# A change to a kernel

A Trainium2 kernel in Tile. Each change is traced through the code before it is run; then its result is given, and at the end why.

## The inputs

From the reference program:

~~~python
D_MODEL = 1024
BATCH = 1
SEQ = 256
DEPTH = 2
CHUNK = 64
QBLOCK = 64
N_EVEN = (DEPTH + 1) // 2
N_ODD = DEPTH // 2
A_HEADS = 8
A_HEAD_DIM = 64
A_WIDTH = A_HEADS * A_HEAD_DIM
IDX_HEADS = 16
IDX_DIM = 64
TOPK_MAX = 256
REL_BUCKETS = 32
REL_MAX_DIST = 128
B_GROUPS = 8
B_GROUP_DIM = 64
B_WIDTH = B_GROUPS * B_GROUP_DIM
B_CHUNK = 128
C_HEADS = 8
C_KEY_DIM = 128
C_VAL_DIM = 128
C_WIDTH = C_HEADS * C_VAL_DIM
D_FF = 2816
CONV_WIDTH = 3
EPS = 1e-6
AB_SPLITS = (A_WIDTH, A_WIDTH, A_WIDTH, IDX_HEADS * IDX_DIM, IDX_DIM, IDX_HEADS, B_WIDTH, B_WIDTH)
AB_IN = sum(AB_SPLITS)
C_SPLITS = (C_HEADS * C_KEY_DIM, C_HEADS * C_KEY_DIM, C_WIDTH, C_WIDTH)
C_IN = sum(C_SPLITS)
F32 = jnp.float32
DEPTH_2 = 1
DELTA_HEAD_DIM = 128
DELTA_WIDTH = D_MODEL // 2
N_DELTA_HEADS = DELTA_WIDTH // DELTA_HEAD_DIM
SHORT_CONV = 5
POOL_WINDOWS = (2, 4, 8, 16)
N_POOL_GROUPS = len(POOL_WINDOWS)
POOL_WIDTH = D_MODEL - DELTA_WIDTH
POOL_GROUP_DIM = POOL_WIDTH // N_POOL_GROUPS
def setup_inputs(seed=0):
    out = dict(first_inputs(seed))
    for name, value in second_inputs(seed + 1).items():
        if name != "x":
            out[name + "_2"] = value
    return out
def setup_inputs(seed=0):
    import zlib
    import numpy as np
    out = dict(_drawn_inputs(seed))
    spreads = {}
    factors = {'ab_b_s': 4.099,
     'norm_mix_w_2': 3.061,
     'head_norm_w_2': 6.738,
     'pool_scale_2': 3.982,
     'norm_ffn_w_2': 4.169,
     'norm_final_w_2': 2.833}
    for name, (base, spread) in spreads.items():
        noise = np.random.default_rng([zlib.crc32(name.encode()), seed]).standard_normal(out[name].shape)
        drawn = base * np.exp(spread * noise) if base else spread * noise
        out[name] = __import__('jax').numpy.asarray(drawn.astype(out[name].dtype))
    for name, factor in factors.items():
        out[name] = (out[name] * factor).astype(out[name].dtype)
    return out
~~~

## The kernel

This version passes the check below. Parts that the changes do not touch are left out, as marked.

~~~python
from contextlib import ExitStack
import numpy as np
import concourse.bass as bass
import concourse.tile as tile
from concourse import mybir
F32 = mybir.dt.float32
F32R = mybir.dt.float32r
U8 = mybir.dt.uint8
AF = mybir.ActivationFunctionType
OP = mybir.AluOpType
AX = mybir.AxisListType
PSUM = bass.MemoryType.PSUM
DRAM = bass.MemoryType.DRAM
D = 1024
S = 256
# ... lines 16 to 21 left out
CAP = 32
def constants():
# ... lines 24 to 49 left out
    rows = np.concatenate([np.concatenate(inv), (t % 64 != 0).astype(np.float32), np.arange(CAP) + 1.0]).astype(np.float32)[None, :]
    return {"c_base": base, "c_levels": levels, "c_onehot": onehot, "c_rows": rows}
class Kernel:
# ... lines 53 to 79 left out
    def gains(self):
        I = self.I
        rows = (I["mix_norm"][0:1, :], I["ffn_norm"][0:1, :], I["mix_norm"][1:2, :], I["ffn_norm"][1:2, :],
                I["final_norm"].rearrange("(a b) -> a b", a=1), I["norm_mix_w_2"], I["norm_ffn_w_2"],
                I["norm_final_w_2"].rearrange("(a b) -> a b", a=1))
        while len(self.gain_rows) < min(self.gain_at + 2, len(rows)):
            g = self.gain.tile([128, D], F32, name="gain")
            self.load(g, self.row_bc(rows[len(self.gain_rows)], D))
# ... lines 88 to 92 left out
    def plan(self):
        I, u = self.I, []
        def cols(w2, c0, n):
            for m0 in range(0, n, 2):
                m1 = min(2, n - m0)
                b = self.blk(w2, 0, 8, c0 + m0 * 128, m1 * 128)
                u.extend((b, 0, 8, m * 128, m * 128 + 128) for m in range(m1))
        def rows(w2, c0, order=(0, 2, 4, 6)):
            for k0 in order[::2]:
                b = self.blk(w2, k0, 4, c0, 512)
                u.extend((b, k, k + 2, 0, 512) for k in (0, 2))
        def ffn(l):
            wu, wd = I["ffn_w_up"][l], I["ffn_w_down"][l]
            pend = None
            for j0 in range(0, NJ, 2):
                va, vb = self.blk(wu, 0, 8, j0 * 128, 256), self.blk(wu, 0, 8, DFF + j0 * 128, 256)
                vd = self.blk(wd, j0, 2, 0, D)
                for jj in range(2):
                    u.extend((b, 0, 8, jj * 128, jj * 128 + 128) for b in (va, vb))
                    if pend:
                        u.append(pend)
                    pend = (vd, jj, jj + 1, 0, D)
            u.append(pend)
        w = I["ab_w_in"][0]
        cols(w, 2560, 1)
        for c in (1536, 2048, 0, 512):
            cols(w, c, 4)
        for c in (1024, 3152, 2640):
            rows(w, c)
        for c, k in ((0, 0), (1, 0), (0, 4), (1, 4)):
# ... lines 123 to 132 stand in the diff
        w = I["w_in_2"][0]
        cols(w, 2048, 1)
        for c in (512, 2064, 1024, 0):
            cols(w, c, 4)
        rows(w, 1536)
        for c, k in ((0, 4), (1, 4), (0, 0), (1, 0)):
            rows(I["w_out_2"][0], c * 512, (k, k + 2))
        self.units, self.pos, self.ready = u, 0, []
    def prepare(self):
        b, k0, k1, c0, c1 = self.units[self.pos + len(self.ready)]
        nc = self.nc
        if "v" not in b:
            self.fetch(b)
        v = b["v"][:, k0:k1, c0:c1]
        h = self.spl.tile([128, 1024], F32R, name="wh")
        l = self.spl.tile([128, 1024], F32R, name="wl")
        hv = h.rearrange("p (k c) -> p k c", k=k1 - k0)
        lv = l.rearrange("p (k c) -> p k c", k=k1 - k0)
        nc.scalar.copy(hv, v)
        self.low.tensor_tensor(lv, v, hv.bitcast(F32), op=OP.subtract)
        self.ready.append((hv, lv))
# ... lines 154 to 169 left out
    def split_x(self, h, l, src):
        self.nc.scalar.copy(h, src)
        self.nc.vector.tensor_tensor(l, src, h.bitcast(F32), op=OP.subtract)
    def xT(self):
        return self.chunks(self.xtp, "xT", 8)
    @staticmethod
# ... lines 176 to 184 left out
    def formA(self, ps, x, k0, first, last):
        wh, wl = self.take(2, 512)
        xh, xl = x
        for u in range(2):
            k = k0 + u
            for t in range(2):
# ... lines 191 to 194 left out
                self.nc.tensor.matmul(ps[t], b, wh[:, u, :], start=False, stop=last and u == 1)
# ... lines 196 to 200 left out
    def formA_steps(self, x, done, order=(0, 2, 4, 6)):
        ps = []
        def step(i):
            if i == 0:
                ps.extend([self.acc(), self.acc()])
            self.formA(ps, x, order[i], i == 0, i == 3)
            if i == 3:
                done(ps)
        return [lambda i=i: step(i) for i in range(4)]
    def transposes(self, parts, ident=None):
        p = self.tp()
        for i, a in enumerate(parts):
            n, m = a.shape[0], a.shape[1]
            self.nc.tensor.transpose(p[:m, i * 128:i * 128 + n], a, (ident or self.ident)[:n, :n])
        return p
# ... lines 216 to 220 left out
    def norm(self, h, g, dst, junk=None):
        nc = self.nc
        r = []
        for t in range(2):
            ss = self.sm.tile([128, 1], F32, name="ss")
            nc.scalar.activation((junk or dst)[t], h[:, t, :], AF.Square, accum_out=ss)
            r.append(self.rstd(ss, 1.0 / D, 1))
# ... lines 228 to 232 left out
    def normT(self, h, g):
        xn = [self.spl.tile([128, D], F32, name="xn", bufs=2) for _ in range(2)]
        return self.turned(xn, self.norm(h, g, xn))
    def turned(self, xn, halves):
        xh, xl = self.xT()
        late = []
        def low():
            a, b, p = late.pop(0)
            self.nc.vector.tensor_tensor(b, p, a.bitcast(F32), op=OP.subtract)
        for t, q in halves:
            p = self.transposes([xn[t][:, (4 * q + j) * 128:(4 * q + j + 1) * 128] for j in range(4)])
# ... lines 244 to 254 left out
            hs = self.h[:, t, c * 512:(c + 1) * 512]
            self.nc.vector.tensor_tensor(hs, hs, ps[t], op=OP.add)
    def out_steps(self, y, segs):
        ps, seen, out = {}, {}, []
        def step(c, k0, i, last):
            if c not in ps:
                ps[c] = [self.acc(), self.acc()]
            self.formA(ps[c], y[k0], i, c not in seen, last)
            seen[c] = True
            if last:
                self.add_h(c, ps[c])
        for n, (c, k0) in enumerate(segs):
            final = all(a != c for a, _ in segs[n + 1:])
            for i in (0, 2):
# ... lines 269 to 282 stand in the diff
            f()
            for g, *a in side.get(i, ()):
                g(*a)
    def setup(self):
        nc, I, per = self.nc, self.I, self.per
        self.h = per.tile([128, 2, D], F32, name="h")
        for t in range(2):
            self.load(self.h[:, t, :], I["x"][0, t * 128:(t + 1) * 128, :])
        base = per.tile([128, 256], F32, name="base")
        self.load(base, I["c_base"][:, :256])
        self.ident, self.flip = base[:, :128], base[:, 128:]
        self.gain_rows, self.gain_at = [], 0
        self.mhalf = per.tile([128, 32], F32, name="mhalf")
        nc.gpsimd.memset(self.mhalf, -0.5)
    def params(self, pool):
        nc, I, per = self.nc, self.I, self.per
        stage = pool.tile([128, 16, 128], F32, name="yb")[:44]
        rows = lambda a: a.rearrange("(a b) -> a b", b=128)
        for l in range(2):
            self.param(stage[:, 4 * l:4 * l + 3, :], I["ffn_conv_w"][l].rearrange("i (a b) -> a i b", b=128))
            self.param(stage[:, 4 * l + 3, :], rows(I["ffn_conv_b"][l]))
        self.param(stage[:12, 8:13, :], I["conv_w_2"][0].rearrange("i (a b) -> a i b", b=128))
        self.param(stage[:4, 13, :], rows(I["pool_scale_2"][0]))
# ... lines 306 to 312 left out
        for i, n in enumerate(("fwd", "bwd")):
# ... lines 314 to 321 left out
        four = lambda p: p.rearrange("p (a c) -> p a c", a=4)
        def conv(l):
            p = self.transposes([stage[:, 4 * l + i, :] for i in range(4)])
            nc.scalar.copy(self.cw[l], four(p)[:, :, :44])
        def first():
            p = self.transposes([stage[:12, 8 + i, :] for i in range(4)])
            nc.vector.tensor_copy(self.cw2[:, 0:4, :], four(p)[:, :, :12])
# ... lines 329 to 349 left out
    def mixer_ab(self):
        nc, I, sm = self.nc, self.I, self.sm
        with ExitStack() as st:
            sp = st.enter_context(self.tc.tile_pool(name="s1", bufs=1))
            wk = st.enter_context(self.tc.tile_pool(name="s1w", bufs=2))
# ... lines 355 to 418 left out
            def pairs(dst, scale=1.0):
                hold = []
                def step(m):
                    if m % 2 == 0:
                        hold.append(self.mm())
                    p = hold[-1]
                    self.formB(p[:, (m % 2) * S:(m % 2 + 1) * S], x)
                    if m % 2 == 1:
                        nc.scalar.activation(dst[:, m - 1:m + 1, :], p.rearrange("p (a c) -> p a c", a=2), AF.Copy,
                                             scale=scale)
                return [lambda m=m: step(m) for m in range(dst.shape[1])]
            iqT = b8()
            side = [lambda: None, index_keys, lambda: None, index_keys_turned]
            side += [lambda i=i: bias_part(i) for i in range(4)] + [lambda i=i: spatial(i) for i in range(3)]
            self.weave(pairs(iqT), side)
# ... lines 434 to 436 left out
            def scores(t, h0, per):
# ... lines 438 to 445 left out
                for e in range(2):
                    rl = wk.tile([128, 512], F32, name="rl")
# ... lines 448 to 457 left out
            def select(t, rounds):
# ... lines 459 to 463 left out
                if rounds[-1] == 7:
                    nc.vector.tensor_scalar(score[t], score[t], GONE, NEG, op0=OP.not_equal, op1=OP.mult)
                    nc.gpsimd.tensor_tensor(bp[t], bias[:, :, S - W:], score[t][:, None, :].to_broadcast([128, 8, W]),
# ... lines 467 to 523 left out
            gv = self.spl.tile([128, D], F32, name="xn", bufs=2).rearrange("p (t c) -> p t c", t=2)
            gu = self.spl.tile([128, D], F32, name="xn", bufs=2).rearrange("p (t c) -> p t c", t=2)
            def gv_done(ps):
                rr = []
                for t in range(2):
                    nc.scalar.activation(gv[:, t, :], ps[t], AF.Gelu_apprx_tanh)
                    ss = sm.tile([128, 1], F32, name="ss")
                    sqj = wk.tile([128, 512], F32, name="rl")
# ... lines 532 to 562 left out
            main = pairs(qT, 0.125) + pairs(kT) + self.formA_steps(x, v_done)
            main += self.formA_steps(x, held.append) + self.formA_steps(x, held.append)
            self.along(main, {
# ... lines 566 to 574 left out
            out = self.out_steps({0: ya, 4: yb}, ((0, 0), (1, 0), (0, 4), (1, 4)))
            self.weave(out[:4], [lambda: None, lambda: mix(0), lambda: mix(1), gated])
# ... lines 577 to 580 left out
    def ffn(self, l):
        nc, I, sm = self.nc, self.I, self.sm
        wu, wd = I["ffn_w_up"][l], I["ffn_w_down"][l]
        with ExitStack() as st:
            wk = st.enter_context(self.tc.tile_pool(name=f"fw{l}", bufs=3))
# ... lines 586 to 595 left out
            def low(yy):
                gh = wk.tile([128, S], F32R, name="gh")
                gl = wk.tile([128, S], F32R, name="gl")
                self.split_x(gh, gl, yy[:, 0, :])
                return gh, gl
            def down(j, gg):
                wh, wl = [a[:, 0, :].rearrange("p (c n) -> p c n", c=2) for a in self.take(1, D)]
# ... lines 603 to 611 left out
            for j in range(NJ + 1):
# ... lines 613 to 617 left out
                if j < NJ:
                    yy = wk.tile([128, 2, S], F32, name="yy")
# ... lines 620 to 633 left out
    def mixer_c(self):
        nc, I, sm = self.nc, self.I, self.sm
        with ExitStack() as st:
            sp = st.enter_context(self.tc.tile_pool(name="s3", bufs=1))
            wk = st.enter_context(self.tc.tile_pool(name="s3w", bufs=2))
# ... lines 639 to 646 left out
            nc.vector.tensor_tensor(lb, lb, lm[:, None, :].to_broadcast([128, 2, 8]), op=OP.subtract)
# ... lines 648 to 650 left out
            nc.vector.tensor_tensor(lb, lb, lm[:, None, :].to_broadcast([128, 2, 8]), op=OP.mult)
            nc.vector.tensor_tensor(lm, lb[:, 0], lb[:, 1], op=OP.add)
            nc.vector.tensor_tensor(lb[:, 0], lm, lb[:, 0], op=OP.subtract)
            ca = sm.tile([128, 2, 8], F32, name="ca", bufs=1)
            nc.vector.tensor_scalar(ca[:, 0], lb[:, 0], -0.5, 0.5, op0=OP.mult, op1=OP.add)
            nc.vector.tensor_tensor(ca[:, 1], lb[:, 0], ca[:, 0], op=OP.add)
            x = self.normT(self.h, g)
            kk = sp.tile([128, 8, S], F32, name="kk")
            bb = sp.tile([128, 8, S], F32, name="bb")
            qq = sp.tile([128, 8, S], F32, name="qq")
            iv = sp.tile([128, 2, D], F32, name="iv")
            gt = sp.tile([128, 2, D], F32, name="gt")
            two = lambda p: p.rearrange("p (a c) -> p a c", a=2)
            def f_done(m, p):
                nc.scalar.activation(kk[:, m - 1:m + 1, :], two(p), AF.Tanh, scale=0.5)
                for mm in (m - 1, m):
# ... lines 667 to 673 stand in the diff
                hold = []
                def step(m):
                    if m % 2 == 0:
                        hold.append(self.mm())
                    p = hold[-1]
                    self.formB(p[:, (m % 2) * S:(m % 2 + 1) * S], x)
                    if m % 2 == 1:
                        done(m, p)
                return [lambda m=m: step(m) for m in range(8)]
            def i_done(c):
                def f(ps):
                    for t in range(2):
                        nc.scalar.copy(iv[:, t, c * 512:(c + 1) * 512], ps[t])
                return f
            def gate_done(c):
                def f(ps):
                    for t in range(2):
                        gts = gt[:, t, c * 512:(c + 1) * 512]
                        nc.scalar.activation(gts, ps[t], AF.Tanh, scale=0.5)
                        nc.vector.scalar_tensor_tensor(gts, gts, 1.0, ps[t], op0=OP.add, op1=OP.mult)
                return f
            four = lambda p: p.rearrange("p (a c) -> p a c", a=4)
            KQ = {}
            def heads(hp):
                hs = slice(2 * hp, 2 * hp + 2)
                return bb[:, hs, :], kk[:, hs, :], qq[:, hs, :]
            def scan(hp):
                for h in (2 * hp, 2 * hp + 1):
                    nc.vector.tensor_tensor_scan(bb[:, h, :], rst, bb[:, h, :], 0.0, OP.mult, OP.add)
            def level(hp, li):
                b2, k2, q2 = heads(hp)
# ... lines 705 to 721 stand in the diff
                    for t in range(2):
                        ts = slice(t * 128, (t + 1) * 128)
                        nc.tensor.matmul(four(p)[:, 2 * i + t, :], a[:, i, ts], b[:, i, ts], start=True, stop=True)
                nc.vector.copy_predicated(at[:, 2 * hp:2 * hp + 2].rearrange("p h t c -> p (h t) c"),
# ... lines 726 to 739 stand in the diff
                def factors():
                    nc.vector.tensor_tensor(KE, KE, k2, op=OP.mult)
                    nc.gpsimd.tensor_tensor(QE, QE, q2, op=OP.mult)
                def neighbours():
                    products(hp, KE, QE, 6)
# ... lines 745 to 751 stand in the diff
            def tiles(hp):
                KE, QE, eb = KQ[hp]
                p = self.tp()
# ... lines 755 to 778 stand in the diff
                p = self.tp()
                for t in range(2):
                    for i in range(2):
                        h = 2 * hp + i
                        hc = slice(h * 128, (h + 1) * 128)
                        oc = four(p)[:, 2 * t + i, :]
                        if t == 0:
                            nc.tensor.matmul(oc, at[:, h, 0, :], iv[:, 0, hc], start=True, stop=True)
                        else:
# ... lines 788 to 805 stand in the diff
                    self.split_x(ys[0][:, i], ys[1][:, i], pv[:, i])
            for f in pairs(f_done):
                f()
            nc.scalar.activation(bb, kk, AF.Ln)
            nc.vector.tensor_scalar(kk, kk, -1.0, 1.0, op0=OP.mult, op1=OP.add)
# ... lines 811 to 829 stand in the diff
    def norm_norm(self):
        nc, sm = self.nc, self.sm
        g1, g2 = self.gains(), self.gains()
        xn = [self.spl.tile([128, D], F32, name="xn", bufs=2) for _ in range(2)]
        r = []
        for t in range(2):
            ht = self.h[:, t, :]
            s1, s2 = [sm.tile([128, 1], F32, name=n) for n in ("ss", "ss2")]
            nc.scalar.activation(xn[t], ht, AF.Square, accum_out=s1)
            nc.vector.tensor_tensor(ht, ht, g1, op=OP.mult)
            nc.scalar.activation(xn[t], ht, AF.Square, accum_out=s2)
            r1 = self.rstd(s1, 1.0 / D, 1)
            nc.gpsimd.tensor_tensor(s2, s2, r1, op=OP.mult)
            nc.gpsimd.tensor_tensor(s2, s2, r1, op=OP.mult)
            r2 = self.rstd(s2, 1.0 / D, 1, "rboth")
            nc.gpsimd.tensor_tensor(r2, r2, r1, op=OP.mult)
            r.append((r1, r2))
        def halves():
            for t in range(2):
                for q in range(2):
                    c = slice(q * 512, q * 512 + 512)
                    nc.vector.scalar_tensor_tensor(xn[t][:, c], self.h[:, t, c], r[t][1], g2[:, c], op0=OP.mult, op1=OP.mult)
                    yield t, q
        x = self.turned(xn, halves())
# ... lines 854 to 856 left out
    def mixer_d(self):
        nc, I, sm = self.nc, self.I, self.sm
        with ExitStack() as st:
            sp = st.enter_context(self.tc.tile_pool(name="s5", bufs=1))
            wk = st.enter_context(self.tc.tile_pool(name="s5w", bufs=2))
# ... lines 862 to 867 left out
            four = lambda a: a.rearrange("p (h c) -> p h c", h=4)
# ... lines 869 to 877 left out
            def qkv(first, dst):
                def silu(m):
                    d2 = dst[0][:, m:m + 2, :]
                    th = wk.tile([128, 2, S], F32, name="W1", bufs=3)
                    nc.scalar.activation(th, d2, AF.Tanh, scale=0.5)
                    nc.vector.scalar_tensor_tensor(d2, th, 1.0, d2, op0=OP.add, op1=OP.mult)
                def step(m):
                    if m == 0:
                        dst.append(sp.tile([128, 4, S], F32, name="kT" if first == 4 else "vT"))
                    if m < 4:
                        p = self.mm()
                        self.low = nc.gpsimd
                        self.formB(p[:, :S], x)
                        self.low = nc.vector
                    if m == 2 or m == 4:
                        silu(m - 2)
                    if m < 4:
                        conv(p[:, :S], first + m, dst[0][:, m, :])
                return [lambda m=m: step(m) for m in range(5)]
            def to_tokens(src, dst, t):
                p = self.transposes([src[:, h, t * 128:(t + 1) * 128] for h in range(4)])
                nc.scalar.copy(dst[:, t], four(p))
# ... lines 900 to 906 left out
            def rates(i):
# ... lines 908 to 911 left out
                elif i == 1:
# ... lines 913 to 915 left out
                    nc.vector.tensor_tensor(xa, ab[:, :, :, 0, :], dtb[:, None, :, :].to_broadcast([128, 2, 2, 4]), op=OP.add)
# ... lines 917 to 920 left out
                elif i == 2:
# ... lines 922 to 928 left out
                    nc.gpsimd.tensor_tensor(ax, ee, ax, op=OP.subtract)
                    nc.gpsimd.tensor_scalar(xa, xa, 0.0, None, op0=OP.max)
                elif i == 3:
# ... lines 932 to 936 left out
                    nc.gpsimd.tensor_tensor(gg, ln, nea[:, None, :, :].to_broadcast([128, 2, 2, 4]), op=OP.mult)
# ... lines 938 to 948 left out
            def keys(i):
                if i < 2:
                    to_tokens(kT[0], kt, i)
                    sq = wk.tile([128, 4, 128], F32, name="ov")
                    nc.scalar.activation(sq, kt[:, i], AF.Square)
                    nc.vector.tensor_reduce(ssk[:, 4 * i:4 * i + 4], sq, axis=AX.X, op=OP.add)
                elif i == 2:
                    rk = self.rstd(ssk, 0.25, 8)
                    nc.gpsimd.tensor_scalar(rk, rk, 0.5, None, op0=OP.mult)
                    for t, e in ((0, nc.vector), (1, nc.gpsimd)):
                        e.tensor_tensor(kt[:, t], kt[:, t], rk[:, 4 * t:4 * t + 4, None].to_broadcast([128, 4, 128]), op=OP.mult)
                else:
                    t = i - 3
                    p = self.transposes([kt[:, t, h, :] for h in range(4)])
                    nc.scalar.copy(kT[0][:, :, t * 128:(t + 1) * 128], four(p))
            eye4 = self.ident[:, None, :].to_broadcast([128, 4, 128])
            lvl = lambda i: self.levels[:, i:i + 1, :].to_broadcast([128, 4, 128])
            m4 = lambda a: a[:, None, :].to_broadcast([128, 4, 128])
# ... lines 967 to 969 left out
            for n, g in enumerate(groups):
                T[g] = t4(sp, f"T{n}")
                nc.gpsimd.tensor_copy(T[g], eye4)
            def decays(n):
                d, t = g = groups[n]
                p = self.transposes([G[:, d, t, h:h + 1].to_broadcast([128, 128]) for h in range(4)])
                Cn[g], DT[g] = t4(sp, f"Cn{n}"), t4(sp, f"DT{n}")
                nc.vector.tensor_tensor(DT[g], four(p), G[:, d, t, :, None].to_broadcast([128, 4, 128]), op=OP.subtract)
                nc.gpsimd.tensor_tensor(Cn[g], DT[g], m4(self.mask_cs[d]), op=OP.add)
                if d == t:
                    e = 127 if d == 0 else 0
                    nc.vector.tensor_tensor(kdc[:, d, :], four(p)[:, :, e], G[:, d, t, :], op=OP.subtract)
                    nc.scalar.activation(kdc[:, d, :], kdc[:, d, :], AF.Exp)
                else:
                    qdec[d] = t4(sp, f"qdec{d}")
                    nc.scalar.activation(qdec[d], four(p), AF.Exp)
# ... lines 986 to 991 left out
            def products(t):
                PK[t] = self.acc()
                for h in range(4):
                    kk = kT[0][:, h, t * 128:(t + 1) * 128]
                    nc.tensor.matmul(PK[t][:, h * 128:(h + 1) * 128], kk, kk, start=True, stop=True)
            def matrix(n):
                d, t = g = groups[n]
                U[g] = t4(sp, f"U{n}")
                for h in range(4):
                    nc.vector.scalar_tensor_tensor(Cn[g][:, h, :], four(PK[t])[:, h, :], nbet[:, t, d, h:h + 1],
                                                   Cn[g][:, h, :], op0=OP.mult, op1=OP.mult)
                nc.vector.copy_predicated(T[g], lvl(7 if d == 0 else 0), Cn[g])
            def turned(n):
                g = groups[n]
                p = self.transposes([T[g][:, h, :] for h in range(4)])
                nc.scalar.copy(U[g], four(p))
# ... lines 1008 to 1014 left out
            def level(n):
                li, g = 1 + n // 4, groups[n % 4]
                d, t = g
                def first():
                    W1[g] = wk.tile([128, 4, 128], F32, name="W1", bufs=3)
                    nc.scalar.copy(W1[g], four(product(Cn[g], U[g])))
                def second():
                    p = product(T[g], W1[g])
                    nc.vector.copy_predicated(U[g], lvl(li if d == 0 else 7 + li), four(p))
                def third():
                    if li < 6:
                        p = self.transposes([U[g][:, h, :] for h in range(4)])
                        nc.scalar.copy(T[g], four(p))
                        return
                    i = n % 4
                    vb[g], kd[g] = t4(sp, f"Cn{i}"), t4(sp, f"T{i}")
                    nc.vector.tensor_tensor(vb[g], vt[:, t], hbet[:, t, d, :, None].to_broadcast([128, 4, 128]), op=OP.mult)
# ... lines 1032 to 1047 stand in the diff
                    qs = self.spl.tile([128, D], F32, name="xn", bufs=2).rearrange("p (a b) -> p a b", a=4)
                    nc.gpsimd.tensor_tensor(qs, qT[0], qT[0], op=OP.mult)
                    qT.append(qs)
                elif i > 1:
                    t = i - 2
                    d = 1 - t
                    nc.gpsimd.tensor_tensor(qdec[d], qdec[d], qT[0][:, :, t * 128:(t + 1) * 128], op=OP.mult)
                    p = self.acc()
                    for h in range(4):
                        nc.tensor.matmul(p[:, h * 128:(h + 1) * 128], kT[0][:, h, t * 128:(t + 1) * 128],
                                         qT[0][:, h, t * 128:(t + 1) * 128], start=True, stop=True)
                    for d in range(2):
                        nc.vector.tensor_tensor(DT[d, t], DT[d, t], four(p), op=OP.mult)
                else:
# ... lines 1062 to 1072 left out
            def pool_load(gi):
                p = self.mm()
                self.formB(p[:, :S], x)
                buf = self.spl.tile([128, D], F32, name="xn", bufs=2)
# ... lines 1077 to 1080 left out
            def pool_sum(gi):
                buf = pool[gi]
                cur, first, step, i = buf[:, :280], 0, 1, 1
                while step < 2 << gi:
                    nxt = buf[:, i * 280:(i + 1) * 280]
                    first += step
                    nc.gpsimd.tensor_tensor(nxt[:, first:], cur[:, first:], cur[:, first - step:280 - step], op=OP.add)
                    cur, step, i = nxt, step * 2, 3 - i
                pool[gi] = buf[:, 16:272], cur[:, 15 + (1 << gi):]
            def pool_mean(gi):
                up, cur = pool[gi]
                pm = t4(wk, "De").rearrange("p h c -> p (h c)")[:, :S]
                nc.vector.scalar_tensor_tensor(pm, cur[:, :S], 1.0 / (2 << gi), up, op0=OP.mult, op1=OP.subtract)
                for e, c0 in enumerate((0, S - 8)):
                    pe = pm[:, c0:c0 + 8]
                    nc.gpsimd.tensor_tensor(pe, cur[:, c0:c0 + 8], inv[:, gi, e, :], op=OP.mult)
                    nc.gpsimd.tensor_tensor(pe, pe, up[:, c0:c0 + 8], op=OP.subtract)
# ... lines 1098 to 1103 left out
            def pool_low(gi):
                nc.vector.scalar_tensor_tensor(yP[1][:, gi, :], pool[gi], psc[:, gi:gi + 1], yP[0][:, gi, :].bitcast(F32),
                                               op0=OP.mult, op1=OP.subtract)
            vn, st1, wT, ov = {}, {}, {}, {}
            def into(p, a, b):
                for h in range(4):
                    nc.tensor.matmul(p[:, h * 128:(h + 1) * 128], a[:, h, :], b[:, h, :], start=True, stop=True)
                return four(p)
            def start(d):
                g, o = (d, d), (d, 1 - d)
                p = into(self.tp(), U[g], vb[g])
                vn[g] = t4(wk, "De")
                nc.scalar.copy(vn[g], p)
                p = into(self.mm(), kd[o], U[o])
                wT[d] = wk.tile([128, 4, 128], F32, name="W1", bufs=3)
                nc.vector.tensor_scalar(wT[d], p, -1.0, None, op0=OP.mult)
            def state(d):
                p = into(self.tp() if d else self.mm(), kd[d, d], vn[d, d])
                st1[d] = t4(wk, "st1")
                (nc.scalar.copy if d else nc.vector.tensor_copy)(st1[d], p)
            def fresh(d):
# ... lines 1125 to 1130 left out
                vn[o] = wk.tile([128, 4, 128], F32, name="W1", bufs=3)
                nc.scalar.copy(vn[o], four(p))
            def outputs(t):
                p = self.mm()
                d = 1 - t
                for h in range(4):
                    hc = slice(h * 128, (h + 1) * 128)
                    nc.tensor.matmul(p[:, hc], DT[0, t][:, h, :], vn[0, t][:, h, :], start=True, stop=False)
                    nc.tensor.matmul(p[:, hc], DT[1, t][:, h, :], vn[1, t][:, h, :], start=False, stop=False)
                    nc.tensor.matmul(p[:, hc], qdec[d][:, h, :], st1[d][:, h, :], start=False, stop=True)
                sso = sm.tile([128, 4], F32, name="sso4")
                ov[t] = wk.tile([128, 512], F32, name="ov")
                for h in range(4):
                    nc.scalar.activation(four(ov[t])[:, h, :], four(p)[:, h, :], AF.Square, scale=sc[:, 4 * t + h:4 * t + h + 1],
                                         accum_out=sso[:, h:h + 1])
                r = self.rstd(sso, 1.0 / 128, 4)
                nc.gpsimd.tensor_scalar(r, r, 0.5, None, op0=OP.mult)
                nc.gpsimd.tensor_tensor(r, r, sc[:, 4 * t:4 * t + 4], op=OP.mult)
                for h in range(4):
                    nc.vector.scalar_tensor_tensor(ov[t][:, h * 128:(h + 1) * 128], four(p)[:, h, :], r[:, h:h + 1], ghd,
                                                   op0=OP.mult, op1=OP.mult)
                nc.vector.tensor_tensor(ov[t], ov[t], gz[0][:, t, :], op=OP.mult)
            y = []
            def outputs_turned(t):
                if t == 0:
                    y.extend(a[:, :4] for a in self.xT())
                p = self.transposes([ov[t][:, h * 128:(h + 1) * 128] for h in range(4)])
                cs = slice(t * 128, (t + 1) * 128)
                self.split_x(y[0][:, :, cs], y[1][:, :, cs], four(p))
# ... lines 1160 to 1167 left out
            self.weave(qkv(4, kT), [call(rates, i) for i in (1, 2, 3)])
            vs, qs = qkv(8, vT), qkv(0, qT)
            column = lambda n: vs[n]()
            for step in (((pool_load, 0), (keys, 0), (keys, 1), (rates, 4)),
                         ((pool_sum, 0), (pool_load, 1), (keys, 2), (decays, 0)),
                         ((pool_mean, 0), (exps, 0), (pool_load, 2), (keys, 3), (keys, 4), (pool_sum, 1), (decays, 1)),
                         ((pool_mean, 1), (exps, 1), (products, 0), (pool_out, 0), (pool_load, 3), (decays, 2), (pool_sum, 2)),
                         ((pool_low, 0), (exps, 2), (pool_mean, 2), (matrix, 0), (pool_out, 1), (column, 0), (decays, 3),
                          (pool_sum, 3)),
                         ((pool_low, 1), (exps, 3), (pool_mean, 3), (matrix, 1), (products, 1), (pool_out, 2), (turned, 0),
                          (column, 1)),
                         ((pool_low, 2), (matrix, 2), (pool_out, 3), (turned, 1), (column, 2)),
                         ((pool_low, 3), (matrix, 3), (turned, 2), (column, 3)),
# ... lines 1181 to 1187 stand in the diff
                if n < 4:
                    dense.append(call(late_decays, n))
            self.weave(lv[:24], dense + [call(queries, i) for i in (2, 3, 0, 1)])
            for f in lv[24:]:
                f()
            out = self.out_steps({0: y, 4: yP}, ((0, 4), (1, 4), (0, 0), (1, 0)))
            tail = [lambda: start(0), lambda: start(1), lambda: (state(0), state(1)), lambda: (fresh(0), fresh(1)),
                    lambda: outputs(0), lambda: outputs(1), lambda: outputs_turned(0), lambda: outputs_turned(1)]
            self.weave(self.formA_steps(x, z_done) + out[:4], tail)
            for f in out[4:]:
                f()
        self.dump("h6", self.h.rearrange("p a b -> p (a b)"))
    def moe(self):
        nc, I, sm = self.nc, self.I, self.sm
# ... lines 1202 to 1224 left out
        with ExitStack() as st:
            sp = st.enter_context(self.tc.tile_pool(name="s6", bufs=1))
            wk = st.enter_context(self.tc.tile_pool(name="s6w", bufs=2))
# ... lines 1228 to 1230 left out
            parts = sp.tile([128, 2, 2, D], F32R, name="sct")
# ... lines 1232 to 1237 left out
            tmp = st2.enter_context(self.tc.tile_pool(name="s6t", bufs=1))
            rw, iot = self.rw, self.crow[:, None, 64 + S:]
            xn = tmp.tile([128, 2, D], F32, name="xn2")
            xnT = sp.tile([128, 2, 8, S], F32, name="xgT")[:, 0]
            for t, q in self.norm(self.h, g, [xn[:, t, :] for t in range(2)]):
                p = self.transposes([xn[:, t, (4 * q + j) * 128:(4 * q + j + 1) * 128] for j in range(4)])
                nc.scalar.copy(xnT[:, 4 * q:4 * q + 4, t * 128:(t + 1) * 128], p.rearrange("p (j c) -> p j c", j=4))
            for t in range(2):
# ... lines 1246 to 1249 left out
                nc.vector.tensor_reduce(nmx, p[:, :NE], axis=AX.X, op=OP.max, negate=True)
# ... lines 1251 to 1254 left out
            for t in range(2):
                nc.scalar.copy(parts[:, 0, t, :], xn[:, t, :])
                nc.gpsimd.tensor_tensor(parts[:, 1, t, :], xn[:, t, :], parts[:, 0, t, :].bitcast(F32), op=OP.subtract)
# ... lines 1258 to 1274 left out
            for t in range(2):
                nc.vector.tensor_tensor(oh[:, t], iot.to_broadcast([128, NE, CAP]),
                                        slot[:, t, :, None].to_broadcast([128, NE, CAP]), op=OP.is_equal)
# ... lines 1278 to 1290 left out
            def scatter_rows(t, e0):
                rp = wk.tile([128, 4, 4, CAP], F32, name="rp")
                src = oh[:, t, e0:e0 + 4, :].bitcast(F32)
                for e in range(4):
                    nc.vector.tensor_scalar(rp[:, e], src[:, e:e + 1, :].to_broadcast([128, 4, CAP]),
# ... lines 1296 to 1299 left out
            def expert(e):
                x = lambda k: xgT[:, k, e * CAP:(e + 1) * CAP]
                pg = []
                hg = wk.tile([128, 512], F32, name="hg")
# ... lines 1304 to 1326 left out
                hT = wk.tile([128, 4, 128], F32, name="hT")
# ... lines 1328 to 1332 left out
                def back(c):
                    yv = wk.tile([128, 512], F32, name="yv")
# ... lines 1335 to 1360 left out
    def run(self):
# ... lines 1362 to 1366 left out
        with ExitStack() as st:
            self.spl = st.enter_context(self.tc.tile_pool(name="spl", bufs=4))
# ... lines 1369 to 1393 left out
def kernel(**inputs):
# ... lines 1395 to 1400 left out
    for n, a in named.items():
        arrays[f"in_{n}_dram"] = a
        aps[n] = nc.dram_tensor(f"in_{n}_dram", a.shape, mybir.dt.from_np(a.dtype), kind="ExternalInput").ap()
    out = nc.dram_tensor("out_0_dram", (1, S, D), F32, kind="ExternalOutput").ap()
# ... lines 1405 to 1409 left out
~~~

## The check

Each version is built for the chip and then run in the instruction-level simulator with its race detector on. The run must end, and the outputs must be finite and agree with the reference within bounds. A version can fail by a data race, a semaphore race, a deadlock, NaN or inf, wrong values, a read of memory that it has not written, or a refusal by the build. The simulator fills memory that was never written with NaN and refuses most reads of bytes that still belong to an earlier tile. Tile gives a tile its slot at its first write; tiles of one tag take their slots in the order in which the code first writes them, while other ready work may be reordered; a deadlock over slots is found when the kernel is built.

## Change 1, to the kernel above

~~~diff
--- before.py
+++ after.py
@@ -123,10 +123,14 @@
             rows(I["ab_w_out"][0], c * 512, (k, k + 2))
         ffn(0)
         w = I["c_w_in"][0]
-        for c in (1024, 1536, 0, 512):
-            cols(w, c, 4)
-        for c in (2048, 2560, 3072, 3584):
-            rows(w, c)
+        cols(w, 1024, 8)
+        cols(w, 0, 2)
+        rows(w, 2048)
+        cols(w, 256, 2)
+        rows(w, 3072)
+        cols(w, 512, 4)
+        rows(w, 2560)
+        rows(w, 3584)
         for c, k in ((0, 0), (1, 0), (0, 4), (1, 4)):
             rows(I["c_w_out"][0], c * 512, (k, k + 2))
         ffn(1)
@@ -269,14 +273,25 @@
                 out.append(lambda c=c, k0=k0, i=i, last=final and i == 2: step(c, k0, i, last))
         return out
     @staticmethod
-    def weave(main, side, lead=0):
+    def weave(main, side, rest=0):
         n, m, done = len(main), len(side), 0
         for i, f in enumerate(main):
             f()
-            want = m * max(0, i + 1 - lead) // (n - lead)
+            want = min(m, m * (i + 1) // (n - rest))
             while done < want:
                 side[done]()
                 done += 1
+    @staticmethod
+    def pipeline(items, delays, order=None):
+        made = {}
+        def step(s):
+            for i in order or range(len(delays)):
+                n = s - delays[i]
+                if 0 <= n < len(items):
+                    if i == 0:
+                        made[n] = items[n]()
+                    made[n][i]()
+        return [lambda s=s: step(s) for s in range(len(items) + max(delays))]
     @staticmethod
     def along(main, side):
         for i, f in enumerate(main):
@@ -667,7 +682,7 @@
                     nc.vector.tensor_scalar(kk[:, mm, :], kk[:, mm, :], ca[:, 0, mm:mm + 1], ca[:, 1, mm:mm + 1],
                                             op0=OP.mult, op1=OP.add)
             def q_done(m, p):
-                th = wk.tile([128, 512], F32, name="X", bufs=5)
+                th = wk.tile([128, 512], F32, name="X", bufs=6)
                 nc.scalar.activation(th, p, AF.Tanh, scale=0.5)
                 nc.vector.scalar_tensor_tensor(qq[:, m - 1:m + 1, :], two(th), 1.0, two(p), op0=OP.add, op1=OP.mult)
             def pairs(done):
@@ -705,17 +720,18 @@
                 B = 2 << li
                 hf = B // 2
                 cut = lambda a: a.rearrange("p h (n b) -> p (h n) b", b=B)
-                x2 = wk.tile([128, 512], F32, name="X", bufs=5)
+                x2 = wk.tile([128, 512], F32, name="X", bufs=6)
                 Xv, bv = cut(two(x2)), cut(b2)
-                def decay():
+                def differences():
                     ref = bv[:, :, hf - 1:hf].to_broadcast([128, 512 // B, hf])
                     nc.vector.tensor_tensor(Xv[:, :, :hf], ref, bv[:, :, :hf], op=OP.subtract)
                     nc.gpsimd.tensor_tensor(Xv[:, :, hf:], bv[:, :, hf:], ref, op=OP.subtract)
+                def decay():
                     nc.scalar.activation(x2, x2, AF.Exp)
                 def factors():
                     nc.vector.tensor_tensor(Xv[:, :, :hf], Xv[:, :, :hf], cut(k2)[:, :, :hf], op=OP.mult)
                     nc.gpsimd.tensor_tensor(Xv[:, :, hf:], Xv[:, :, hf:], cut(q2)[:, :, hf:], op=OP.mult)
-                return decay, factors, lambda: products(hp, two(x2), two(x2), li)
+                return differences, decay, factors, lambda: products(hp, two(x2), two(x2), li)
             def products(hp, a, b, mask):
                 p = self.tp()
                 for i in range(2):
@@ -726,14 +742,15 @@
                                           self.levels[:, mask:mask + 1, :].to_broadcast([128, 4, 128]), four(p))
             def chunk_ends(hp):
                 b2, k2, q2 = heads(hp)
-                KE = two(wk.tile([128, 512], F32, name="X", bufs=5))
-                QE = two(wk.tile([128, 512], F32, name="X", bufs=5))
+                KE = two(wk.tile([128, 512], F32, name="X", bufs=6))
+                QE = two(wk.tile([128, 512], F32, name="X", bufs=6))
                 eb = sm.tile([128, 8, 1], F32, name="eb")
                 KQ[hp] = KE, QE, eb
+                c64 = lambda a: a.rearrange("p h (n b) -> p (h n) b", b=64)
+                last = c64(b2)[:, :, 63:64]
+                def differences():
+                    nc.vector.tensor_tensor(c64(KE), last.to_broadcast([128, 8, 64]), c64(b2), op=OP.subtract)
                 def decay():
-                    c64 = lambda a: a.rearrange("p h (n b) -> p (h n) b", b=64)
-                    last = c64(b2)[:, :, 63:64]
-                    nc.vector.tensor_tensor(c64(KE), last.to_broadcast([128, 8, 64]), c64(b2), op=OP.subtract)
                     nc.scalar.activation(KE, KE, AF.Exp)
                     nc.scalar.activation(QE, b2, AF.Exp)
                     nc.scalar.activation(eb, last, AF.Exp)
@@ -745,7 +762,7 @@
                     for i in range(2):
                         nc.vector.tensor_scalar(KE[:, i, 0:64], KE[:, i, 0:64], eb[:, 4 * i + 1, :], None, op0=OP.mult)
                         nc.vector.tensor_scalar(QE[:, i, 192:256], QE[:, i, 192:256], eb[:, 4 * i + 2, :], None, op0=OP.mult)
-                return decay, factors, neighbours
+                return differences, decay, factors, neighbours
             def diagonal(hp):
                 b2, k2, q2 = heads(hp)
                 products(hp, k2, q2, 14)
@@ -755,24 +772,6 @@
                 for i in range(2):
                     nc.tensor.matmul(p[:, i * 128:(i + 1) * 128], KE[:, i, :128], QE[:, i, 128:], start=True, stop=True)
                 nc.scalar.copy(ax[:, 2 * hp:2 * hp + 2, :], two(p[:, :256]))
-            def decay_steps():
-                items = []
-                none = lambda: None
-                for hp in range(4):
-                    items += [lambda hp=hp, li=li: level(hp, li) for li in range(6)]
-                    items += [lambda hp=hp: chunk_ends(hp),
-                              lambda hp=hp: (lambda: hp < 3 and scan(hp + 1), none, lambda: diagonal(hp)),
-                              lambda hp=hp: (none, none, lambda: tiles(hp))]
-                made = {}
-                def step(n):
-                    if n < len(items):
-                        made[n] = items[n]()
-                        made[n][0]()
-                    if 0 <= n - 1 < len(items):
-                        made[n - 1][1]()
-                    if 0 <= n - 2 < len(items):
-                        made[n - 2][2]()
-                return [lambda n=n: step(n) for n in range(len(items) + 2)]
             y = self.chunks(sp, "yT", 8)
             O = {}
             def outputs(hp):
@@ -788,18 +787,20 @@
                             nc.tensor.matmul(oc, ax[:, h, :], iv[:, 0, hc], start=True, stop=False)
                             nc.tensor.matmul(oc, at[:, h, 1, :], iv[:, 1, hc], start=False, stop=True)
                 sso = sm.tile([128, 4], F32, name="sso4")
-                ov = wk.tile([128, 512], F32, name="X", bufs=5)
+                ov = self.spl.tile([128, D], F32, name="xn", bufs=2)[:, :512]
                 for j in range(4):
                     nc.scalar.activation(four(ov)[:, j, :], four(p)[:, j, :], AF.Square, accum_out=sso[:, j:j + 1])
                 r = self.rstd(sso, 0.25 / 128, 4)
                 nc.gpsimd.tensor_scalar(r, r, 0.25, None, op0=OP.mult)
+                O[hp] = p, r, ov
+            def outputs_scaled(hp):
+                p, r, ov = O[hp]
                 for j in range(4):
                     nc.vector.scalar_tensor_tensor(four(ov)[:, j, :], four(p)[:, j, :], r[:, j:j + 1], gco, op0=OP.mult,
                                                    op1=OP.mult)
-                nc.vector.tensor_tensor(two(ov), two(ov), gt[:, :, hp * 256:(hp + 1) * 256], op=OP.mult)
-                O[hp] = ov
+                nc.gpsimd.tensor_tensor(two(ov), two(ov), gt[:, :, hp * 256:(hp + 1) * 256], op=OP.mult)
             def outputs_turned(hp):
-                p = self.transposes([four(O[hp])[:, j, :] for j in range(4)])
+                p = self.transposes([four(O[hp][2])[:, j, :] for j in range(4)])
                 pv = p.rearrange("p (t i c) -> p i t c", t=2, i=2)
                 ys = [a[:, 2 * hp:2 * hp + 2, :].rearrange("p i (t c) -> p i t c", t=2) for a in y]
                 for i in range(2):
@@ -811,19 +812,26 @@
             qs = pairs(q_done)
             qs[0]()
             qs[1]()
-            dense = qs[2:]
-            for done in (i_done(0), i_done(1), gate_done(0)):
-                dense += self.formA_steps(x, done)
+            dense = self.formA_steps(x, i_done(0)) + qs[2:4] + self.formA_steps(x, gate_done(0)) + qs[4:]
+            dense += self.formA_steps(x, i_done(1)) + self.formA_steps(x, gate_done(1))
+            out = self.out_steps({0: [a[:, :4] for a in y], 4: [a[:, 4:] for a in y]}, ((0, 0), (1, 0), (0, 4), (1, 4)))
             scan(0)
-            steps = decay_steps()
-            self.weave(dense, steps[:29])
-            self.weave(self.formA_steps(x, gate_done(1)),
-                       steps[29:31] + [lambda: outputs(0)] + steps[31:33] + [lambda: outputs_turned(0), lambda: outputs(1)]
-                       + steps[33:35] + [lambda: outputs_turned(1)])
-            out = self.out_steps({0: [a[:, :4] for a in y], 4: [a[:, 4:] for a in y]}, ((0, 0), (1, 0), (0, 4), (1, 4)))
-            self.weave(out[:4], steps[35:37] + [lambda: outputs(2)] + steps[37:] + [lambda: outputs(3),
-                                                                                   lambda: outputs_turned(2)])
-            outputs_turned(3)
+            none = lambda: None
+            def after(item, f, hp):
+                return lambda: (lambda a: a[:3] + (lambda: [a[3](), f(hp)],))(item())
+            items = []
+            for hp in range(4):
+                new = [lambda hp=hp, li=li: level(hp, li) for li in range(6)]
+                new += [lambda hp=hp: chunk_ends(hp),
+                        lambda hp=hp: (none, none, lambda: hp < 3 and scan(hp + 1), lambda: diagonal(hp)),
+                        lambda hp=hp: (none, none, none, lambda: tiles(hp))]
+                if hp:
+                    for i, f in enumerate((outputs, outputs_scaled, outputs_turned)):
+                        new[2 * i + 3] = after(new[2 * i + 3], f, hp - 1)
+                items += new
+            steps = self.pipeline(items, (0, 1, 2, 3), (1, 2, 0, 3))
+            steps += [lambda f=f: f(3) for f in (outputs, outputs_scaled, outputs_turned)]
+            self.weave(dense + out[:4], steps)
             for f in out[4:]:
                 f()
         self.dump("h3", self.h.rearrange("p a b -> p (a b)"))
@@ -1032,16 +1040,6 @@
                     by = kdc[:, d, :, None] if d == t else eg[:, d, t, :, None]
                     nc.gpsimd.tensor_tensor(kd[g], kt[:, t], by.to_broadcast([128, 4, 128]), op=OP.mult)
                 return first, second, third
-            def pipeline(items, delays, order=None):
-                made = {}
-                def step(s):
-                    for i in order or range(len(delays)):
-                        n = s - delays[i]
-                        if 0 <= n < len(items):
-                            if i == 0:
-                                made[n] = items[n]()
-                            made[n][i]()
-                return [lambda s=s: step(s) for s in range(len(items) + max(delays))]
             sc = sm.tile([128, 8], F32, name="sc8", bufs=1)
             def queries(i):
                 if i == 0:
@@ -1181,7 +1179,7 @@
                          ((column, 4), (turned, 3))):
                 for f, n in step:
                     f(n)
-            lv = pipeline([lambda n=n: level(n) for n in range(24)], (0, 1, 3))
+            lv = self.pipeline([lambda n=n: level(n) for n in range(24)], (0, 1, 3))
             dense = [lambda: [to_tokens(vT[0], vt, t) for t in range(2)]]
             for n in range(5):
                 dense.append(qs[n])
~~~

### Trace

1. The diff, hunk by hunk.
 - `plan`: the order of `c_w_in` units.
 - `weave`: `lead` becomes `rest`. `pipeline` becomes a static method with an `order`.
 - `q_done`, `level`, `chunk_ends`: tag `X` of `s3w` goes from 5 to 6 slots, and `decay` splits into `differences` and `decay`, giving four stages.
 - `decay_steps` is removed.
 - `outputs`: `ov` moves to tag `xn` of `spl`, the PSUM tile `p` and `r` now live on in `O[hp]`, and `outputs_scaled` is new with its gate multiply on GpSimd.
 - The drive of `mixer_c`: a new `dense`, `items`, and one `weave`.
 - `mixer_d`: the local `pipeline` is gone and `self.pipeline` is called.

2. Weights are taken strictly in plan order; does the new plan match the new consumers? The plan gives 8 units at 1024, 2 at 0, 4 row units at 2048, 2 at 256, 4 at 3072, 4 at 512, 4 at 2560, 4 at 3584. The code runs `pairs(f_done)` for 8, `qs[0]` and `qs[1]`, `i_done(0)` for 4, `qs[2:4]`, `gate_done(0)`, `qs[4:]`, `i_done(1)`, `gate_done(1)`. Columns 2048 and 2560 are the two halves of `iv`; 3072 and 3584 are the gates. Each `rows` call yields k = 0, 2, 4, 6, the order of `formA_steps`. Kinds, counts and columns agree one for one.

3. `weave` with `rest=0` gives `min(m, m*(i+1)//n)`, the old value with `lead=0`. No printed caller passes `lead`; callers in omitted lines are not visible. In `mixer_d`, `(0, 1, 3)` with `order=None` runs the same body as the removed local function.

4. The counts. `dense` has 4+2+4+4+4+4 = 22 entries, and with `out[:4]` n = 26. There are 4·9 = 36 items, so 36+3 = 39 steps, plus 3 closing ones: m = 42. After main entry i, 42(i+1)//26 steps are done: i=0 gives 1, i=5 gives 9, i=7 gives 12, i=11 gives 19, i=12 gives 21, i=17 gives 29, i=21 gives 35, i=22 gives 37, i=25 gives 42. All side steps run.

5. Is `qq` read before it is written? `factors` is stage 2, so item n reads at step n+2. Head pair 1 starts at item 9: step 11 runs after i=7, and its columns finish at i=5. Pair 2: item 18, step 20, after i=12; `qs[5]` is i=11. Pair 3: item 27, step 29, after i=18; `qs[7]` is i=13. Pair 0 has `qs[0]` and `qs[1]` ahead of the weave. Every write is traced first.

6. Is `iv` or `gt` read too soon? `outputs(0)` hangs on item 12, step 15, after i=9; `i_done(0)` ended at i=3. `outputs_scaled(0)` is item 14, step 17, after i=11; `gate_done(0)` ended at i=9. `outputs(2)`, needing the second half of `iv`, is item 30, step 33, after i=21; `i_done(1)` ended at i=17. `outputs_scaled(2)` is item 32, step 35, the 36th, after i=22; `gate_done(1)` ends at i=21, one main entry earlier. That margin is narrow but positive.

7. `out[:4]` runs at i=22..25 on y chunks 0..3, from pairs 0 and 1. `outputs_turned(1)` is item 25, step 28, the 29th, after i=17. `out[4:]` runs after the weave, when `outputs_turned(3)`, the 42nd step, is done.

8. Stage order (1, 2, 0, 3). `made[n]` is filled at step n by stage 0 and used by stage 1 at step n+1. The scan of pair hp+1 is stage 2 of item 9hp+7, hence step 9hp+9. The first `differences` reading that `bb` is stage 0 of item 9hp+9, the same step. Since 2 precedes 0 in the tuple, the in-place scan is traced first and the dependency points the right way. `scan(0)` is called beforehand.

9. `after` takes `a[:3]` and a fourth function calling `a[3]()` then `f(hp)`. Every item now returns four functions, including the `none` tuples, and the `hp` bindings come from defaults or arguments. `tiles(hp-1)` is item 8 of the earlier pair, so it precedes `outputs(hp-1)` by four steps; for pair 3, `tiles` is step 38 and `outputs(3)` the next.

10. `X` slots. At stage 0 of item n, levels n, n-1, n-2, n-3 can be live: four. At the pair boundary, `KE` and `QE` of item 6 live until `tiles` at step 11, stage 3, while items 9, 10 and 11 have begun in stage 0: 2+3 = 5. A `th` between steps adds one that ends in its own call, never over 6. At step 7 `QE` is first written with `KE`, 5 and 4 live: four. No first write needs a slot freed only by later code.

11. Does the PSUM tile held in `O[hp]` stop its own release? `outputs` fills a `tp` tile A after item 3's products. Item 4's products take B, item 5's products take C, and only then does `outputs_scaled` read A. The `tp` slot count is in omitted lines. With three slots all fit. With two, C needs B's slot; B ends at item 4's `copy_predicated`, which depends on nothing after A, and slots come from a free pool, so C takes B's. A lives on, then `outputs_turned` asks for its own. Only a single slot would lock. `out_steps` holds four `acc` banks and `mm` needs at least one of eight, so the sum leaves room for two or three.

12. `ov` in `xn`: two slots of [128, D]. `normT`'s pair is last read by transposes before this. Only one `ov` is live at a time: `outputs(0)` is at step 15, turned at 19, `outputs(1)` at 24. `[:, :512]` rearranges to [128,4,128] and [128,2,256]; the latter matches `gt[:, :, hp*256:(hp+1)*256]`. The Square writes all 512 columns first. `r` has no other `rstd` call in printed code between outputs and scaling.

13. GpSimd operands: `two(ov)` and `gt` are both SBUF. The Trainium skill says GpSimd cannot touch PSUM; the PSUM reads stay on `nc.vector.scalar_tensor_tensor`. `chunk_ends` keeps its order: KE by `differences`, Exp, `factors`, `neighbours`, then the `eb` scaling, two steps ahead of `tiles`. `QE` and `eb` are first written in `decay`, ahead of readers.

14. Space: `X` grows one slot of 2 KiB per partition, and `xn` already exists. The total cannot be formed from printed lines, and the growth is small.

15. Weighing. Weight order, data order and slots all close. The riskiest new access is the PSUM tile and `gt` read in `outputs_scaled`; `want = min(m, m * (i + 1) // (n - rest))` puts pair 2's read one entry after `gate_done(1)`, and the free slot pool closes the `tp` hold. Remaining doubt lies in the omitted PSUM counts, space and `lead` callers. The forecast is a pass.

Verdict before the run: it passes the check (chance of passing: 86 in 100).

### Result

The version passed the check.

## Why change 1 passed

A near version read memory that it had not written, or went out of bounds:

~~~text
RuntimeError: Attempt to read data for sbuf tensor iv_3650 (id: 464) accessed memory that's potentially conflicting with
  - tik_223 (line 396, 
~~~

From that version to this one:

~~~diff
--- before.py
+++ after.py
@@ -124,8 +124,12 @@
         ffn(0)
         w = I["c_w_in"][0]
-        for c in (1024, 1536, 0, 512):
-            cols(w, c, 4)
-        for c in (2048, 2560, 3072, 3584):
-            rows(w, c)
+        cols(w, 1024, 8)
+        cols(w, 0, 2)
+        rows(w, 2048)
+        cols(w, 256, 2)
+        rows(w, 3072)
+        cols(w, 512, 4)
+        rows(w, 2560)
+        rows(w, 3584)
         for c, k in ((0, 0), (1, 0), (0, 4), (1, 4)):
             rows(I["c_w_out"][0], c * 512, (k, k + 2))
@@ -809,7 +813,6 @@
             qs[0]()
             qs[1]()
-            dense = qs[2:]
-            for done in (i_done(0), i_done(1), gate_done(0), gate_done(1)):
-                dense += self.formA_steps(x, done)
+            dense = self.formA_steps(x, i_done(0)) + qs[2:4] + self.formA_steps(x, gate_done(0)) + qs[4:]
+            dense += self.formA_steps(x, i_done(1)) + self.formA_steps(x, gate_done(1))
             out = self.out_steps({0: [a[:, :4] for a in y], 4: [a[:, 4:] for a in y]}, ((0, 0), (1, 0), (0, 4), (1, 4)))
             scan(0)
@@ -825,5 +828,5 @@
                 if hp:
                     for i, f in enumerate((outputs, outputs_scaled, outputs_turned)):
-                        new[2 * i + 1] = after(new[2 * i + 1], f, hp - 1)
+                        new[2 * i + 3] = after(new[2 * i + 3], f, hp - 1)
                 items += new
             steps = self.pipeline(items, (0, 1, 2, 3), (1, 2, 0, 3))
~~~

The place most exposed is the first read of `iv` and `gt` by pair 0's output stages. Python's call order is the program order, so a reader woven in ahead of its producer reads bytes the tile has not yet been given. That follows from the code and from the stated check: a tile gets its slot at first write.

In the near version `dense = qs[2:]` puts six entries ahead of `i_done(0)`, which fills the first half of `iv` at entry 9. With `new[2 * i + 1]`, `outputs(0)` hangs on item 10, the 14th side step. 42·9//26 = 14, so it runs after entry 8, one entry early. The message names `iv` and a conflict with `tik_223`, likely the earlier tile still owning those bytes.

In the passing version `dense = self.formA_steps(x, i_done(0)) + qs[2:4]` fills that half by entry 3, and `new[2 * i + 3]` moves the read to the 16th step, after entry 9. `gate_done(0)` also ends at entry 9, ahead of `outputs_scaled(0)` after entry 11; with the near order it would end at entry 17. The plan hunk keeps the weights in step. By count, the reorder alone would also place the reads after the writes (not run).

On a chip. No chip run of this version is shown, and a pass in the simulator leaves that open.

The trace in hindsight. The forecast was right. Step 6 decided it: it counted `outputs(0)` after entry 9 against `iv` ready at 3, and the later halves of `iv` and `gt` with a margin of one entry for `outputs_scaled(2)`. Step 2 checked the weight order that goes with it. Step 11 rested on left-out lines: "leaves room for two or three" `tp` slots and the free-pool argument were guesses about counts not printed. The pass settles that the build found no slot deadlock and enough space, and that no left-out `weave` call breaks on the removed `lead`.

To carry over. When side steps are woven among producers, turn each woven index into a main-entry number and compare it with the entry that last writes every tile read, doing this again for both the producer order and the hook positions. Where weights are taken in plan order, check the plan against the new producer order as well.
